# A change to a kernel

A Trainium2 kernel in Tile. Each change is traced through the code before it is run; then its result is given, and at the end why.

## The inputs

From the reference program:

~~~python
D_MODEL = 2048
BATCH = 1
SEQ = 256
DEPTH = 1
HEAD_DIM = 128
ROPE_DIM = HEAD_DIM // 4
ROPE_THETA = 500000.0
BLK = 128
RMS_EPS = 1e-6
DIL_GROUPS = ((128, 1), (512, 4), (2048, 16))
N_DIL_GROUPS = len(DIL_GROUPS)
DIL_HEADS = 4
DIL_WIDTH = N_DIL_GROUPS * DIL_HEADS * HEAD_DIM
DIL_OUT = DIL_HEADS * HEAD_DIM
DIFF_HEADS = 4
DIFF_QK = DIFF_HEADS * 2 * HEAD_DIM
DIFF_OUT = DIFF_HEADS * 2 * HEAD_DIM
IN_SPLITS = (DIL_WIDTH, DIL_WIDTH, DIL_WIDTH, DIFF_QK, DIFF_QK, DIFF_OUT, D_MODEL, D_MODEL)
D_IN = sum(IN_SPLITS)
D_FF = 5632
kernel_name = 'hybrid_dilated_diff_macaron_layer'
_drawn_inputs = setup_inputs
def setup_inputs(seed: int = 0) -> dict:
    key = jax.random.key(seed)
    ks = jax.random.split(key, 32)
    f32 = jnp.float32
    def dense(k, fan_in, fan_out):
        return jax.random.normal(k, (DEPTH, fan_in, fan_out), f32) * fan_in ** -0.5
    def gain(k, n):
        return 1.0 + 0.02 * jax.random.normal(k, (DEPTH, n), f32)
    def small(k, n):
        return 0.1 * jax.random.normal(k, (DEPTH, n), f32)
    x = jax.random.normal(ks[0], (BATCH, SEQ, D_MODEL), f32)
    positions = (jnp.arange(SEQ, dtype=jnp.int32)[None, :]
                 + jax.random.randint(ks[1], (BATCH, 1), 0, 1024, dtype=jnp.int32))
    return {
        'x': x,
        'positions': positions,
        'ffn1_norm': gain(ks[2], D_MODEL),
        'ffn1_w_gate': dense(ks[3], D_MODEL, D_FF),
        'ffn1_w_up': dense(ks[4], D_MODEL, D_FF),
        'ffn1_w_down': dense(ks[5], D_FF, D_MODEL),
        'mix_norm': gain(ks[6], D_MODEL),
        'w_in': dense(ks[7], D_MODEL, D_IN),
        'dil_q_norm': gain(ks[8], HEAD_DIM),
        'dil_k_norm': gain(ks[9], HEAD_DIM),
        'diff_q_norm': gain(ks[10], HEAD_DIM),
        'diff_k_norm': gain(ks[11], HEAD_DIM),
        'diff_lq1': small(ks[12], HEAD_DIM),
        'diff_lk1': small(ks[13], HEAD_DIM),
        'diff_lq2': small(ks[14], HEAD_DIM),
        'diff_lk2': small(ks[15], HEAD_DIM),
        'diff_subln': gain(ks[16], 2 * HEAD_DIM),
        'w_dil_branch': dense(ks[17], DIL_OUT, D_MODEL),
        'w_diff_branch': dense(ks[18], DIFF_OUT, D_MODEL),
        'w_out': dense(ks[19], D_MODEL, D_MODEL),
        'ffn2_norm': gain(ks[20], D_MODEL),
        'ffn2_w_gate': dense(ks[21], D_MODEL, D_FF),
        'ffn2_w_up': dense(ks[22], D_MODEL, D_FF),
        'ffn2_w_down': dense(ks[23], D_FF, D_MODEL),
    }
def setup_inputs(seed=0):
    import zlib
    import numpy as np
    out = dict(_drawn_inputs(seed))
    spreads = {}
    factors = {'ffn1_norm': 5.712,
     'mix_norm': 4.023,
     'dil_q_norm': 30.072,
     'dil_k_norm': 29.239,
     'diff_q_norm': 6.834,
     'diff_k_norm': 7.088,
     'diff_subln': 49.703,
     'ffn2_norm': 25.91}
    for name, (base, spread) in spreads.items():
        noise = np.random.default_rng([zlib.crc32(name.encode()), seed]).standard_normal(out[name].shape)
        drawn = base * np.exp(spread * noise) if base else spread * noise
        out[name] = jnp.asarray(drawn.astype(out[name].dtype))
    for name, factor in factors.items():
        out[name] = (out[name] * factor).astype(out[name].dtype)
    return out
~~~

## The kernel

This version passes the check below.

~~~python
import heapq
import itertools
import math
from contextlib import ExitStack
import concourse.bass as bass
import concourse.tile as tile
from concourse import mybir
from concourse.masks import make_identity
from concourse._compat import with_exitstack
F32 = mybir.dt.float32
F32R = mybir.dt.float32r
I32 = mybir.dt.int32
AF = mybir.ActivationFunctionType
ALU = mybir.AluOpType
AX = mybir.AxisListType
PSUM = bass.MemoryType.PSUM
P = 128
NT = 2
S = P * NT
D = 2048
KD = D // P
FF = 5632
KF = FF // P
CH = 512
LEAD = 56
BLOCK_WAIT = 8
GRP = 2
RAW_BUFS = 4
SPL_BUFS = 5
FFN_SPL = 0
FFN_RAW = 2
WINO = (3, 5)
WINO_DOWN = (3, 6)
HALVES = (6, 5)
DIL_G, DIL_H = 3, 4
DIFF_H = 4
ROPE = 32
EPS = 1e-6
SCALE = P ** -0.5
NEG = -1.0e30
LAM_INIT = 0.8 - 0.6 * math.exp(0.0)
INV_FREQ = [float.fromhex(s) for s in (
    '0x1.0p+0', '0x1.c2ef76p-2', '0x1.8d275ep-3', '0x1.5dc95ap-4', '0x1.341190p-5', '0x1.0f5386p-6',
    '0x1.ddee9cp-8', '0x1.a4ee40p-9', '0x1.72ba44p-10', '0x1.46831ap-11', '0x1.1f91f0p-12',
    '0x1.fa8b84p-14', '0x1.be2188p-15', '0x1.88ec22p-16', '0x1.5a0f4ep-17', '0x1.30c94ep-18')]
TWO_PI = (6.25, 17.0 / 512.0, -19.0 * 2.0 ** -20)
TWO_PI_REST = 2.0 * math.pi - sum(TWO_PI)
MAGIC = 12582912.0
@with_exitstack
def hybrid_layer_kernel(ctx: ExitStack, tc: tile.TileContext, a: dict, out: bass.AP):
    nc = tc.nc
    const = ctx.enter_context(tc.tile_pool(name="const", bufs=1))
    small = ctx.enter_context(tc.tile_pool(name="small", bufs=4))
    wraw = ctx.enter_context(tc.tile_pool(name="wraw", bufs=RAW_BUFS))
    wspl = ctx.enter_context(tc.tile_pool(name="wspl", bufs=SPL_BUFS))
    work = ctx.enter_context(tc.tile_pool(name="work", bufs=1))
    dram = ctx.enter_context(tc.tile_pool(name="dram", bufs=2, space=bass.MemoryType.DRAM))
    ps_mm = ctx.enter_context(tc.tile_pool(name="ps_mm", bufs=4, space=PSUM))
    ps_tr = ctx.enter_context(tc.tile_pool(name="ps_tr", bufs=2, space=PSUM))
    ps_s = ctx.enter_context(tc.tile_pool(name="ps_s", bufs=1, space=PSUM))
    groups = 0
    last_hi = last_lo = None
    later = []
    serial = itertools.count()
    def defer(wait, fn):
        heapq.heappush(later, (groups + wait, next(serial), fn))
    def tick():
        nonlocal groups
        groups += 1
        while later and later[0][0] <= groups:
            heapq.heappop(later)[2]()
    def flush():
        while later:
            heapq.heappop(later)[2]()
    more_spl = []
    more_raw = []
    spl_turn, raw_turn = itertools.count(), itertools.count()
    def raw_tile():
        pool = wraw
        if more_raw and next(raw_turn) % (RAW_BUFS + FFN_RAW) >= RAW_BUFS:
            pool = more_raw[0]
        return pool.tile([P, GRP, CH], F32, name="raw")
    def split_tiles():
        pool = wspl
        if more_spl and next(spl_turn) % (SPL_BUFS + FFN_SPL) >= SPL_BUFS:
            pool = more_spl[0]
        return pool.tile([P, GRP, CH], F32R, name="w_hi"), pool.tile([P, GRP, CH], F32R, name="w_lo")
    def parts(src, n=GRP):
        nonlocal last_hi, last_lo
        hi, lo = split_tiles()
        last_hi = nc.scalar.activation(hi[:, :n], src, AF.Copy)
        last_lo = nc.vector.tensor_tensor(lo[:, :n], src, hi[:, :n].bitcast(F32), op=ALU.subtract)
        return hi, lo
    def weight_groups(w, n0, nk):
        nonlocal last_hi, last_lo
        for k0 in range(0, nk, GRP):
            raw = raw_tile()
            hi, lo = split_tiles()
            step = 1 if groups == 0 else GRP
            for g in range(0, GRP, step):
                ks = slice(g, g + step)
                nc.sync.dma_start(raw[:, ks], w[(k0 + g) * P:(k0 + g + step) * P, n0:n0 + CH]
                                  .rearrange("(k p) n -> p k n", p=P))
                last_hi = nc.scalar.activation(hi[:, ks], raw[:, ks], AF.Copy)
                last_lo = nc.vector.tensor_tensor(lo[:, ks], raw[:, ks], hi[:, ks].bitcast(F32), op=ALU.subtract)
            yield k0, hi, lo
    def linear(w, n0, xh, xl, nk, ahead=None):
        ps = [ps_mm.tile([P, CH], F32, name="mm") for _ in range(NT)]
        for k0, hi, lo in weight_groups(w, n0, nk):
            if ahead is not None and k0:
                ahead(k0 // GRP)
            for kk in range(GRP):
                k = k0 + kk
                if ahead is not None and k == 1:
                    ahead(0)
                for t in range(NT):
                    sl = slice(t * P, (t + 1) * P)
                    nc.tensor.matmul(ps[t], xh[:, k, sl], hi[:, kk], start=k == 0, stop=False)
                    nc.tensor.matmul(ps[t], xh[:, k, sl], lo[:, kk], start=False, stop=False)
                    nc.tensor.matmul(ps[t], xl[:, k, sl], hi[:, kk], start=False, stop=k == nk - 1)
            tick()
        return ps
    def three(ps, xs, ws, start, stop):
        (h, l), (wh, wl) = xs, ws
        nc.tensor.matmul(ps, h, wh, start=start, stop=False)
        nc.tensor.matmul(ps, h, wl, start=False, stop=False)
        nc.tensor.matmul(ps, l, wh, start=False, stop=stop)
    def sums_of_x(pool, pairs, xh, xl, name):
        sx = {}
        for u in pairs:
            f = raw_tile()
            x, sm = f[:, 0].rearrange("p (k s) -> p k s", s=S), f[:, 1].rearrange("p (i m) -> p i m", m=P)
            nc.vector.tensor_tensor(x, xh[:, 2 * u:2 * u + 2].bitcast(F32), xl[:, 2 * u:2 * u + 2].bitcast(F32),
                                    op=ALU.add)
            a00, a01, a10, a11 = x[:, 0, :P], x[:, 1, :P], x[:, 0, P:], x[:, 1, P:]
            nc.vector.tensor_tensor(sm[:, 0], a10, a11, op=ALU.add)
            nc.vector.tensor_tensor(sm[:, 1], sm[:, 0], a00, op=ALU.subtract)
            nc.vector.tensor_tensor(sm[:, 2], a10, a00, op=ALU.subtract)
            nc.vector.tensor_tensor(sm[:, 3], a01, sm[:, 1], op=ALU.subtract)
            h, l = pool.tile([P, 4, P], F32R, name=f"{name}_h{u}"), pool.tile([P, 4, P], F32R, name=f"{name}_l{u}")
            nc.scalar.activation(h, sm, AF.Copy)
            nc.vector.tensor_tensor(l, sm, h.bitcast(F32), op=ALU.subtract)
            sx[u] = h, l
        return sx
    roles = itertools.count()
    def two_chunks(cols, xh, xl, nk, sx, tmp):
        four = [ps_mm.tile([P, CH], F32, name="mm") for _ in range(4)]
        def other():
            tr = [ps_tr.tile([P, 2, S], F32, name="tr").rearrange("p a b -> p (a b)") for _ in range(2)]
            sc = ps_s.tile([P, 2, CH], F32, name="s")
            return [*tr, sc[:, 0], sc[:, 1]]
        (c00, c01, c10, c11), (p1, p5, p6, p7) = (four, other()) if next(roles) % 2 else (other(), four)
        c = ((c00, c01), (c10, c11))
        e, u2, x, y = (tmp.tile([P, CH], F32, name=n) for n in ("e", "u2", "x", "y"))
        nu, first_sum, last_sum = nk // 2, min(sx), max(sx)
        for u in range(nu):
            raw = []
            for w, n0 in cols:
                r = raw_tile()
                nc.sync.dma_start(r, w[2 * u * P:(2 * u + 2) * P, n0:n0 + CH].rearrange("(k p) n -> p k n", p=P))
                raw.append(r)
            op = lambda k, t: (xh[:, 2 * u + k, t * P:(t + 1) * P], xl[:, 2 * u + k, t * P:(t + 1) * P])
            if u not in sx:
                for i in range(2):
                    hi, lo = parts(raw[i])
                    for k in range(2):
                        for t in range(NT):
                            three(c[t][i], op(k, t), (hi[:, k], lo[:, k]), u == 0 and k == 0, u == nu - 1 and k == 1)
                    tick()
                continue
            st, sp = u == first_sum, u == last_sum
            sm = lambda i: (sx[u][0][:, i], sx[u][1][:, i])
            part = lambda hl, k: (hl[0][:, k], hl[1][:, k])
            (b00, b10), (b01, b11) = ([r[:, k] for k in range(2)] for r in raw)
            b = parts(raw[0])
            three(p1, op(0, 0), part(b, 0), st, sp)
            three(c00, op(1, 0), part(b, 1), False, False)
            b = parts(raw[1][:, 1:], 1)
            three(c01, sm(3), part(b, 0), False, False)
            nc.vector.tensor_tensor(b00, b01, b00, op=ALU.subtract)
            nc.vector.tensor_tensor(b01, b01, b11, op=ALU.subtract)
            nc.vector.tensor_tensor(b11, b11, b00, op=ALU.subtract)
            nc.vector.tensor_tensor(b10, b10, b11, op=ALU.subtract)
            tick()
            b = parts(raw[0])
            three(p5, sm(0), part(b, 0), st, sp)
            three(c10, op(1, 1), part(b, 1), False, False)
            b = parts(raw[1])
            three(p7, sm(2), part(b, 0), st, sp)
            three(p6, sm(1), part(b, 1), st, sp)
            tick()
            if sp:
                nc.scalar.activation(e, p1, AF.Copy)
                nc.vector.tensor_tensor(u2, p6, e, op=ALU.add)
                nc.vector.tensor_tensor(x, p5, u2, op=ALU.add)
                nc.vector.tensor_tensor(u2, p7, u2, op=ALU.add)
                nc.vector.tensor_tensor(y, p7, x, op=ALU.add)
        for acc, p in ((e, c00), (u2, c10), (x, c01), (y, c11)):
            nc.vector.tensor_tensor(acc, p, acc, op=ALU.add)
        return (e, x), (u2, y)
    last_pow = []
    def rsqrt_mean(ss, n, cols):
        v = small.tile([P, cols], F32, name=f"rv{cols}")
        nc.vector.tensor_scalar(v, ss, 1.0 / n, EPS, op0=ALU.mult, op1=ALU.add)
        r = small.tile([P, cols], F32, name=f"rr{cols}")
        last_pow.append(nc.gpsimd.tensor_tensor(r, v, mhalf[:, :cols], op=ALU.pow))
        return r
    def split(hi, lo, src, gain=None):
        if gain is None:
            nc.scalar.activation(hi, src, AF.Copy)
            nc.vector.tensor_tensor(lo, src, hi.bitcast(F32), op=ALU.subtract)
        else:
            nc.scalar.activation(hi, src, AF.Copy, scale=gain)
            nc.vector.scalar_tensor_tensor(lo, src, gain, hi.bitcast(F32), op0=ALU.mult, op1=ALU.subtract)
    def to_kmajor(srcs, xh, xl, k0, gains=None):
        for h in range(srcs[0].shape[-1] // (2 * P)):
            tr = ps_tr.tile([P, 2, S], F32, name="tr")
            for b in range(2):
                c = (2 * h + b) * P
                for t in range(NT):
                    nc.tensor.transpose(tr[:, b, t * P:(t + 1) * P], srcs[t][:, c:c + P], ident)
            k = k0 + 2 * h
            if gains is None:
                split(xh[:, k:k + 2], xl[:, k:k + 2], tr)
            else:
                for b in range(2):
                    split(xh[:, k + b], xl[:, k + b], tr[:, b], gains[:, k + b:k + b + 1])
    def turn_blocks(srcs, pool, x=None):
        r = pool.tile([P, 4, NT, 4, 32], F32, name="turned")
        for t in range(NT):
            nc.vector.transpose(r[:, :, t], srcs[t].rearrange("p (kt i q) -> p q kt i", i=32, q=4))
        d = dram.tile([4, P, NT * P], F32, name="blocks")
        nc.gpsimd.dma_start(d.rearrange("a (i q) x -> (a i) q x", q=4), r.rearrange("p q t kt j -> p q (t kt j)"))
        if x is None:
            x = pool.tile([P, 4, NT, 4, 32], F32, name="moved")
        nc.gpsimd.dma_start(x.rearrange("p a t kt j -> p a (t kt j)"), d.rearrange("a p x -> p a x"))
        return x
    def split_blocks(x, xh, xl, k0, gains=None):
        for t in range(NT):
            h, l = (y[:, k0:k0 + 4, t * P:(t + 1) * P].rearrange("p kt (a j) -> p kt a j", j=32) for y in (xh, xl))
            src = x[:, :, t].rearrange("p a kt j -> p kt a j")
            if gains is None:
                split(h, l, src)
            else:
                for kt in range(4):
                    split(h[:, kt], l[:, kt], src[:, kt], gains[:, k0 + kt:k0 + kt + 1])
    def sum_squares(ss, n, src):
        junk = work.tile([P, CH], F32, name="junk")
        nc.scalar.activation(junk, src, AF.Square, accum_out=ss[:, n:n + 1])
    def total(ss):
        tot = small.tile([P, 1], F32, name="tot")
        nc.vector.reduce_sum(tot, ss, axis=AX.X)
        return tot
    xpool = tc.tile_pool(name="xpool", bufs=1, side="right")
    xs = xpool.__enter__().tile([P, NT, D], F32, name="xs")
    x_mid = dram.tile([NT, P, D], F32, name="x_mid", bufs=1)
    xv = a["x"][0].rearrange("(t p) d -> p t d", p=P)
    ident = const.tile([P, P], F32, name="ident")
    make_identity(nc, ident)
    mhalf = const.tile([P, 8], F32, name="mhalf")
    nc.vector.memset(mhalf, -0.5)
    table = const.tile([P, 1], F32, name="table")
    nc.scalar.activation(table, mhalf[:, :1], AF.Silu)
    def gain_columns(names, name):
        n = sum(a[k].shape[1] for k in names) // P
        graw = const.tile([n, P], F32, name=name + "_raw")
        n = 0
        for k in names:
            m = a[k].shape[1] // P
            nc.scalar.dma_start(graw[n:n + m], a[k][0].rearrange("(k p) -> k p", p=P))
            n += m
        ps = ps_tr.tile([P, 2, S], F32, name="tr")
        nc.tensor.transpose(ps[:, 0, :n], graw, ident[:n, :n])
        cols = const.tile([P, n], F32, name=name)
        nc.vector.tensor_copy(cols, ps[:, 0, :n])
        return cols
    xh = const.tile([P, LEAD + KD * S], F32R, name="xh")[:, LEAD:].rearrange("p (k s) -> p k s", s=S)
    xl = const.tile([P, KD * S + P - LEAD], F32R, name="xl")[:, :KD * S].rearrange("p (k s) -> p k s", s=S)
    g1 = gain_columns(["ffn1_norm"], "g1")
    def load_x(i):
        if i < KD // 2:
            if i in (0, 1, 2, 4):
                piece = slice(i * 2 * P, max(2 * i, 1) * 2 * P)
                nc.sync.dma_start(xs[:, :, piece], xv[:, :, piece])
            cols = slice(i * 2 * P, (i + 1) * 2 * P)
            to_kmajor([xs[:, t, cols] for t in range(NT)], xh, xl, 2 * i, g1)
    load_x(0)
    def first_norm():
        ss = [small.tile([P, D // CH], F32, name="ss4") for _ in range(NT)]
        with tc.issue_after(last_hi.ins):
            for n in range(D // CH):
                for t in range(NT):
                    sum_squares(ss[t], n, xs[:, t, n * CH:(n + 1) * CH])
        return [rsqrt_mean(total(ss[t]), D, 1) for t in range(NT)]
    def ffn(wg, wu, wd, norm, done, ahead=None):
        with tc.tile_pool(name="act", bufs=1) as apool, tc.tile_pool(name="actw", bufs=1) as aw, \
                tc.tile_pool(name="actb", bufs=1) as bp, tc.tile_pool(name="acts", bufs=1) as sxp, \
                tc.tile_pool(name="actt", bufs=FFN_RAW) as wt, ExitStack() as spl:
            more_raw.append(wt)
            more_spl.append(spl)
            ah = apool.tile([P, 4 * HALVES[0], S], F32R, name="ah")
            al = apool.tile([P, 4 * HALVES[0], S], F32R, name="al")
            j = 0
            for half, count in enumerate(HALVES):
                down = wd[j * CH:(j + count) * CH]
                for i in range(count):
                    if j == 0:
                        ps = linear(wg, 0, xh, xl, KD, ahead)
                        rs = norm()
                        sg = [aw.tile([P, CH], F32, name=n) for n in ("e", "u2")]
                        for t in range(NT):
                            nc.scalar.activation(sg[t], ps[t], AF.Silu, scale=rs[t])
                        up = linear(wu, 0, xh, xl, KD)
                        sx = sums_of_x(sxp, WINO, xh, xl, "sx")
                    else:
                        out = two_chunks(((wg, j * CH), (wu, j * CH)), xh, xl, KD, sx, aw)
                        sg, up = [o[0] for o in out], [o[1] for o in out]
                        for t in range(NT):
                            nc.scalar.activation(sg[t], sg[t], AF.Silu, scale=rs[t])
                    for t in range(NT):
                        nc.vector.scalar_tensor_tensor(sg[t], up[t], rs[t], sg[t], op0=ALU.mult, op1=ALU.mult)
                    x = turn_blocks(sg, bp)
                    defer(BLOCK_WAIT, lambda x=x, i=i: split_blocks(x, ah, al, 4 * i))
                    j += 1
                sd = sums_of_x(sxp, WINO_DOWN, ah, al, "sd")
                for n in range(0, D // CH, 2):
                    if half and n == D // CH - 2:
                        break
                    y = two_chunks([(down, (n + c) * CH) for c in range(2)], ah, al, 4 * count, sd, aw)
                    for c in range(2):
                        (done if half else part)(n + c, [o[c] for o in y], bp)
                for n in range(D // CH - 2 if half else D // CH, D // CH):
                    done(n, linear(down, n * CH, ah, al, 4 * count), bp)
            more_spl.clear()
            more_raw.clear()
    def part(n, ps, _):
        cols = slice(n * CH, (n + 1) * CH)
        for t in range(NT):
            nc.vector.scalar_tensor_tensor(xs[:, t, cols], ps[t], 0.5, xs[:, t, cols], op0=ALU.mult, op1=ALU.add)
    def residual(n, ps, scale, gains, ss, pool, keep=None):
        cols = slice(n * CH, (n + 1) * CH)
        for t in range(NT):
            nc.vector.scalar_tensor_tensor(xs[:, t, cols], ps[t], scale, xs[:, t, cols],
                                           op0=ALU.mult, op1=ALU.add)
        src = [xs[:, t, cols] for t in range(NT)]
        if keep is not None:
            nc.sync.dma_start(keep.rearrange("t p d -> p t d")[:, :, cols], xs[:, :, cols])
        def turn():
            x = turn_blocks(src, pool)
            defer(BLOCK_WAIT, lambda: split_blocks(x, xh, xl, 4 * n, gains))
        def squares():
            for t in range(NT):
                sum_squares(ss[t], n, src[t])
        if n < D // CH - 1:
            defer(1, turn)
        else:
            defer(2, lambda: to_kmajor(src, xh, xl, 4 * n, gains))
        defer(3, squares)
    H = ROPE // 2
    mask = const.tile([P, DIL_G, S], F32, name="mask")
    dmask = const.tile([P, S], F32, name="dmask")
    cosb = const.tile([P, NT, ROPE], F32, name="cosb")
    sinb = const.tile([P, NT, ROPE], F32, name="sinb")
    qkg = const.tile([P, 4, P], F32, name="qkg")
    neg_lam = const.tile([P, 1], F32, name="neg_lam")
    def masks():
        both = work.tile([P, 2, P], I32, name="junk")
        di, dm = both[:, 0], both[:, 1]
        nc.gpsimd.iota(di, pattern=[[-1, P]], base=0, channel_multiplier=1)
        nc.vector.tensor_scalar(mask[:, 0, P:], di, 0.0, None, op0=ALU.is_lt)
        nc.vector.tensor_scalar(mask[:, 0, :P], di, 0.0, None, op0=ALU.is_gt)
        for g, r in ((1, 4), (2, 16)):
            nc.vector.tensor_scalar(dm, di, r - 1, None, op0=ALU.bitwise_and)
            nc.vector.tensor_scalar(mask[:, g, :P], dm, 0.0, None, op0=ALU.not_equal)
            nc.vector.tensor_tensor(mask[:, g, P:], mask[:, g, :P], mask[:, 0, P:], op=ALU.max)
        nc.vector.tensor_scalar(mask, mask, NEG, None, op0=ALU.mult)
        nc.vector.memset(dmask[:, :P], 0.0)
        nc.vector.tensor_copy(dmask[:, P:], mask[:, 0, P:])
    def rotary():
        posf = const.tile([P, NT], F32, name="posf")
        nc.vector.tensor_copy(posf, pos)
        freq = const.tile([P, H], F32, name="freq")
        for i, f in enumerate(INV_FREQ):
            nc.vector.memset(freq[:, i:i + 1], f)
        ang = const.tile([P, NT, H], F32, name="ang")
        turns = const.tile([P, NT, H], F32, name="turns")
        for t in range(NT):
            nc.vector.tensor_scalar(ang[:, t], freq, posf[:, t:t + 1], None, op0=ALU.mult)
        nc.vector.tensor_scalar(turns, ang, 1.0 / (2.0 * math.pi), MAGIC, op0=ALU.mult, op1=ALU.add)
        nc.vector.tensor_scalar(turns, turns, -MAGIC, None, op0=ALU.add)
        for part in (*TWO_PI, TWO_PI_REST):
            nc.vector.scalar_tensor_tensor(ang, turns, -part, ang, op0=ALU.mult, op1=ALU.add)
        aabs = turns
        nc.vector.scalar_tensor_tensor(aabs, ang, -1.0, ang, op0=ALU.mult, op1=ALU.max)
        hpi = const.tile([P, 1], F32, name="hpi")
        nc.vector.memset(hpi, math.pi / 2.0)
        sh = const.tile([P, NT, H], F32, name="sh")
        chf = const.tile([P, NT, H], F32, name="chf")
        nc.scalar.activation(sh, ang, AF.Sin, scale=0.5)
        nc.scalar.activation(chf, aabs, AF.Sin, scale=-0.5, bias=hpi)
        nc.vector.scalar_tensor_tensor(sinb[:, :, H:], sh, 2.0, chf, op0=ALU.mult, op1=ALU.mult)
        nc.vector.tensor_scalar(sinb[:, :, :H], sinb[:, :, H:], -1.0, None, op0=ALU.mult)
        nc.vector.tensor_tensor(sh, sh, sh, op=ALU.mult)
        for i in range(2):
            nc.vector.tensor_scalar(cosb[:, :, i * H:(i + 1) * H], sh, -2.0, 1.0, op0=ALU.mult, op1=ALU.add)
    pos = const.tile([P, NT], I32, name="pos")
    lam_in = []
    def table_loads():
        with tc.issue_after(last_pow[-1].ins):
            small_loads()
    def small_loads():
        for i, n in enumerate(("dil_q_norm", "dil_k_norm", "diff_q_norm", "diff_k_norm")):
            nc.gpsimd.dma_start(qkg[:, i], a[n].to_broadcast([P, P]))
        lq = work.tile([P, 4, P], F32, name="junk")
        for i, n in enumerate(("diff_lq1", "diff_lk1", "diff_lq2", "diff_lk2")):
            nc.gpsimd.dma_start(lq[:, i], a[n].to_broadcast([P, P]))
        lam_in.append(lq)
        with nc.allow_non_contiguous_dma(reason="256 positions"):
            nc.gpsimd.dma_start(pos, a["positions"].rearrange("b (t p) -> p (b t)", p=P))
    def head_gains():
        lq = lam_in[0]
        le = const.tile([P, 2], F32, name="le")
        for i in range(2):
            nc.vector.tensor_tensor(lq[:, 2 * i], lq[:, 2 * i], lq[:, 2 * i + 1], op=ALU.mult)
            nc.vector.reduce_sum(le[:, i:i + 1], lq[:, 2 * i], axis=AX.X)
        nc.scalar.activation(le, le, AF.Exp)
        nc.vector.tensor_tensor(neg_lam, le[:, 1:2], le[:, 0:1], op=ALU.subtract)
        nc.vector.tensor_scalar(neg_lam, neg_lam, -LAM_INIT, None, op0=ALU.add)
    later_gains = []
    def other_gains():
        cols = gain_columns(["mix_norm", "ffn2_norm", "diff_subln"], "g2")
        gsub = const.tile([P, 2], F32, name="gsub")
        nc.vector.tensor_scalar(gsub, cols[:, 2 * KD:], 1.0 - LAM_INIT, None, op0=ALU.mult)
        later_gains.extend((cols[:, :KD], cols[:, KD:2 * KD], gsub))
    defer(20, other_gains)
    def pinned(fn):
        with tc.issue_after(last_hi.ins), tc.issue_after(last_lo.ins):
            fn()
    defer(34, table_loads)
    defer(28, lambda: pinned(masks))
    defer(40, lambda: pinned(rotary))
    defer(48, lambda: pinned(head_gains))
    ss = [small.tile([P, D // CH], F32, name="ss4") for _ in range(NT)]
    ffn(a["ffn1_w_gate"][0], a["ffn1_w_up"][0], a["ffn1_w_down"][0], first_norm,
        lambda n, ps, pool: residual(n, ps, 0.5, later_gains[0], ss, pool, x_mid), lambda g: load_x(g + 1))
    rstd = []
    mix_ss = ss
    w_in = a["w_in"][0]
    o_dq, o_dk, o_dv = 0, 1536, 3072
    o_fq, o_fk, o_fv = 4608, 5632, 6656
    o_ga, o_gb = 7680, 9728
    first = linear(w_in, o_fq, xh, xl, KD)
    xpool.__exit__(None, None, None)
    mix = ExitStack()
    midc = mix.enter_context(tc.tile_pool(name="midc", bufs=1))
    midw_pool = tc.tile_pool(name="midw", bufs=1)
    midw = midw_pool.__enter__()
    oa_h = midc.tile([P, DIL_H, S], F32R, name="oa_h")
    oa_l = midc.tile([P, DIL_H, S], F32R, name="oa_l")
    ob_h = midc.tile([P, 2 * DIFF_H, S], F32R, name="ob_h")
    ob_l = midc.tile([P, 2 * DIFF_H, S], F32R, name="ob_l")
    def qk_chunk(c0, gain, dst, is_key, ps=None):
        ps = ps or linear(w_in, c0, xh, xl, KD)
        if not rstd:
            rstd.extend(rsqrt_mean(total(mix_ss[t]), D, 1) for t in range(NT))
        q = midw.tile([P, NT, 4, P], F32, name="q")
        sq = work.tile([P, CH], F32, name="junk")
        for t in range(NT):
            qt = q[:, t].rearrange("p h d -> p (h d)")
            nc.scalar.activation(qt, ps[t], AF.Copy, scale=rstd[t])
            s4 = small.tile([P, 4], F32, name="s4")
            sq = work.tile([P, CH], F32, name="junk")
            nc.scalar.activation(sq, qt, AF.Square)
            nc.vector.reduce_sum(s4, sq.rearrange("p (h d) -> p h d", d=P), axis=AX.X)
            r4 = rsqrt_mean(s4, P, 4)
            for h in range(4):
                nc.vector.scalar_tensor_tensor(q[:, t, h], q[:, t, h], r4[:, h:h + 1], qkg[:, gain],
                                               op0=ALU.mult, op1=ALU.mult)
            ra = midw.tile([P, 4, ROPE], F32, name="ra", bufs=2)
            rb = midw.tile([P, 4, ROPE], F32, name="rb", bufs=2)
            cb = cosb[:, t, None, :].to_broadcast([P, 4, ROPE])
            nc.vector.tensor_tensor(ra, q[:, t, :, :ROPE], cb, op=ALU.mult)
            for i in range(2):
                sb = sinb[:, t, None, i * H:(i + 1) * H].to_broadcast([P, 4, H])
                nc.vector.tensor_tensor(rb[:, :, i * H:(i + 1) * H], q[:, t, :, (1 - i) * H:(2 - i) * H], sb,
                                        op=ALU.mult)
            nc.vector.tensor_tensor(q[:, t, :, :ROPE], ra, rb, op=ALU.add)
        src = [q[:, t].rearrange("p h d -> p (h d)") for t in range(NT)]
        if is_key:
            turn_blocks(src, midw, dst)
        else:
            x = q.rearrange("p t h (a j) -> p (t h a j)", j=32).rearrange("p (a t h j) -> p a t h j", a=4, t=NT, h=4)
            turn_blocks(src, midw, x)
            def arrange():
                for t in range(NT):
                    nc.scalar.activation(dst[:, :, t * P:(t + 1) * P].rearrange("p h (a j) -> p h a j", j=32),
                                         x[:, :, t].rearrange("p a h j -> p h a j"), AF.Copy)
            defer(BLOCK_WAIT - 2, arrange)
    def all_keys(k, c, h, nt):
        return k[:, c, :, :nt, h].rearrange("p a t j -> p t a j")
    def keys_out(ps):
        return ps.rearrange("p (t a j) -> p t a j", a=4, j=32)
    def v_chunk(c0, dst, n0):
        ps = linear(w_in, c0, xh, xl, KD)
        for t in range(NT):
            nc.scalar.activation(dst[:, t, n0:n0 + CH], ps[t], AF.Copy, scale=rstd[t])
    def keys(t):
        return (t + 1) * P
    fpool = tc.tile_pool(name="fpool", bufs=1, side="right")
    fp = fpool.__enter__()
    fq = fp.tile([P, 2 * DIFF_H, S], F32, name="fq")
    fk = fp.tile([P, 2, 4, NT, 4, 32], F32, name="fk")
    fv = fp.tile([P, NT, 2 * P * DIFF_H], F32, name="fv")
    for i in range(2):
        qk_chunk(o_fq + i * CH, 2, fq[:, 4 * i:4 * i + 4], False, None if i else first)
        qk_chunk(o_fk + i * CH, 3, fk[:, i], True)
        v_chunk(o_fv + i * CH, fv, i * CH)
    def diff_head(h):
        prs = []
        def scores(t):
            n = keys(t)
            ps = ps_s.tile([P, 2, CH], F32, name="s")
            pr = midw.tile([P, 2, S], F32, name="pr", bufs=2)
            den = small.tile([P, 2], F32, name="den")
            nm = small.tile([P, 2], F32, name="nm")
            for c in range(2):
                i, hh = divmod(2 * h + c, 4)
                nc.tensor.matmul(keys_out(ps[:, c, :n]), fq[:, 2 * h + c, t * P:(t + 1) * P],
                                 all_keys(fk, i, hh, t + 1),
                                 start=True, stop=True)
            for c in range(2):
                nc.vector.scalar_tensor_tensor(pr[:, c, :n], ps[:, c, :n], SCALE, dmask[:, S - n:],
                                               op0=ALU.mult, op1=ALU.add)
            nc.vector.tensor_reduce(nm, pr[:, :, :n], axis=AX.X, op=ALU.max, negate=True)
            for c in range(2):
                nc.scalar.activation(pr[:, c, :n], pr[:, c, :n], AF.Exp, bias=nm[:, c:c + 1],
                                     accum_out=den[:, c:c + 1])
            rd = small.tile([P, 2], F32, name="rd")
            nc.vector.reciprocal(rd, den)
            nc.vector.tensor_tensor(rd[:, 1:2], rd[:, 1:2], neg_lam, op=ALU.mult)
            nc.vector.tensor_scalar(pr[:, 0, :n], pr[:, 0, :n], rd[:, 0:1], None, op0=ALU.mult)
            nc.vector.scalar_tensor_tensor(pr[:, 0, :n], pr[:, 1, :n], rd[:, 1:2], pr[:, 0, :n],
                                           op0=ALU.mult, op1=ALU.add)
            prs.append(pr)
        def turn():
            aT = ps_tr.tile([P, 2, S], F32, name="tr")
            for t in range(NT):
                for kt in range(t + 1):
                    nc.tensor.transpose(aT[:, kt, t * P:(t + 1) * P], prs[t][:, 0, kt * P:(kt + 1) * P], ident)
            at = midw.tile([P, 2, S], F32, name="at", bufs=2)
            nc.scalar.activation(at[:, 0], aT[:, 0], AF.Copy)
            nc.scalar.activation(at[:, 1, P:], aT[:, 1, P:], AF.Copy)
            prs.append(at)
        def values():
            at = prs[2]
            on = midw.tile([P, NT, 2 * P], F32, name="on", bufs=1)
            for t in range(NT):
                po = ps_s.tile([P, 2, CH], F32, name="s")
                for kt in range(t + 1):
                    nc.tensor.matmul(po[:, 0, :2 * P], at[:, kt, t * P:(t + 1) * P],
                                     fv[:, kt, h * 2 * P:(h + 1) * 2 * P], start=kt == 0, stop=kt == t)
                so = small.tile([P, 1], F32, name="so")
                nc.scalar.activation(on[:, t], po[:, 0, :2 * P], AF.Square, accum_out=so)
                ro = rsqrt_mean(so, 2 * P, 1)
                nc.scalar.activation(on[:, t], po[:, 0, :2 * P], AF.Copy, scale=ro)
            prs.append(on)
        def turn_out():
            on = prs[3]
            tr = ps_tr.tile([P, 2, S], F32, name="tr")
            for b in range(2):
                for t in range(NT):
                    nc.tensor.transpose(tr[:, b, t * P:(t + 1) * P], on[:, t, b * P:(b + 1) * P], ident)
            for b in range(2):
                split(ob_h[:, 2 * h + b], ob_l[:, 2 * h + b], tr[:, b], later_gains[2][:, b:b + 1])
        return (0, lambda: scores(0)), (2, lambda: scores(1)), (5, turn), (7, values), (10, turn_out)
    for h in range(DIFF_H):
        for wait, stage in diff_head(h):
            defer(8 + 14 * h + wait, stage)
    dpool = tc.tile_pool(name="dpool", bufs=1)
    dp = dpool.__enter__()
    dq = dp.tile([P, DIL_G * DIL_H, S], F32, name="dq")
    dk = dp.tile([P, DIL_G, 4, NT, DIL_H, 32], F32, name="dk")
    dv = dp.tile([P, NT, DIL_G * DIL_H * P], F32, name="dv")
    for g in range(DIL_G):
        qk_chunk(o_dq + g * CH, 0, dq[:, 4 * g:4 * g + 4], False)
        qk_chunk(o_dk + g * CH, 1, dk[:, g], True)
        v_chunk(o_dv + g * CH, dv, g * CH)
    flush()
    fpool.__exit__(None, None, None)
    def dil_head(h):
        prs = []
        pts = []
        po = []
        def scores(t):
            n = keys(t)
            ps = ps_s.tile([P, 2, CH], F32, name="s")
            pf = ps.rearrange("p a b -> p (a b)")[:, :DIL_G * n].rearrange("p (g n) -> p g n", n=n)
            for g in range(DIL_G):
                nc.tensor.matmul(keys_out(pf[:, g]), dq[:, 4 * g + h, t * P:(t + 1) * P], all_keys(dk, g, h, t + 1),
                                 start=True, stop=True, skip_group_check=True)
            pr = midw.tile([P, DIL_G, S], F32, name="pr", bufs=2)
            pv = pr.rearrange("p g n -> p (g n)")[:, :DIL_G * n].rearrange("p (g n) -> p g n", n=n)
            nc.vector.scalar_tensor_tensor(pv, pf, SCALE, mask[:, :, S - n:], op0=ALU.mult, op1=ALU.add)
            nm = small.tile([P, 1], F32, name="nm1")
            nc.vector.tensor_reduce(nm, pv, axis=AX.XY, op=ALU.max, negate=True)
            den = small.tile([P, 1], F32, name="den1")
            nc.scalar.activation(pv, pv, AF.Exp, bias=nm, accum_out=den)
            rd = small.tile([P, 1], F32, name="rd1")
            nc.vector.reciprocal(rd, den)
            nc.vector.tensor_scalar(pv, pv, rd, None, op0=ALU.mult)
            prs.append(pv)
        def turn(g):
            tr = ps_tr.tile([P, 2, S], F32, name="tr")
            for t in range(NT):
                for kt in range(t + 1):
                    nc.tensor.transpose(tr[:, kt, t * P:(t + 1) * P], prs[t][:, g, kt * P:(kt + 1) * P], ident)
            pt = midw.tile([P, 2, S], F32, name="at", bufs=2)
            nc.scalar.activation(pt[:, 0], tr[:, 0], AF.Copy)
            nc.scalar.activation(pt[:, 1, P:], tr[:, 1, P:], AF.Copy)
            pts.append(pt)
        def values(g):
            if g == 0:
                po.append(ps_tr.tile([P, 2, S], F32, name="tr"))
            o, pt = po[0], pts[g]
            col = (4 * g + h) * P
            nc.tensor.matmul(o[:, 0, :S], dv[:, 0, col:col + P], pt[:, 0], start=g == 0, stop=False)
            nc.tensor.matmul(o[:, 0, P:S], dv[:, 1, col:col + P], pt[:, 1, P:], start=False,
                             stop=g == DIL_G - 1)
            if g == DIL_G - 1:
                split(oa_h[:, h], oa_l[:, h], o[:, 0, :S])
        return ((0, lambda: scores(0)), (1, lambda: scores(1)), (3, lambda: turn(0)),
                (4, lambda: (values(0), turn(1))), (5, lambda: (values(1), turn(2))), (6, lambda: values(2)))
    for h in range(DIL_H):
        for wait, stage in dil_head(h):
            defer(2 + 5 * h + wait, stage)
    gpool = tc.tile_pool(name="gpool", bufs=1, side="right")
    gp = gpool.__enter__()
    sig = gp.tile([P, NT, D], F32, name="sig")
    for n in range(D // CH):
        ps = linear(w_in, o_ga + n * CH, xh, xl, KD)
        for t in range(NT):
            nc.scalar.activation(sig[:, t, n * CH:(n + 1) * CH], ps[t], AF.Sigmoid, scale=rstd[t])
    flush()
    dpool.__exit__(None, None, None)
    midw_pool.__exit__(None, None, None)
    ypool = tc.tile_pool(name="ypool", bufs=1)
    yp = ypool.__enter__()
    yh = yp.tile([P, KD, S], F32R, name="yh")
    yl = yp.tile([P, KD, S], F32R, name="yl")
    ywpool = tc.tile_pool(name="yw", bufs=2)
    yw = ywpool.__enter__()
    ybpool = tc.tile_pool(name="yb", bufs=1)
    yb = ybpool.__enter__()
    for n in range(D // CH):
        ps = linear(w_in, o_gb + n * CH, xh, xl, KD)
        sgb = []
        for t in range(NT):
            z = yw.tile([P, CH], F32, name="z")
            nc.scalar.activation(z, ps[t], AF.Sigmoid, scale=rstd[t])
            sgb.append(z)
        pa = linear(a["w_dil_branch"][0], n * CH, oa_h, oa_l, DIL_H)
        ys = [yw.tile([P, CH], F32, name="y") for _ in range(NT)]
        def dil_part(n=n, pa=pa, ys=ys):
            for t in range(NT):
                nc.vector.tensor_tensor(ys[t], pa[t], sig[:, t, n * CH:(n + 1) * CH], op=ALU.mult)
        defer(2, dil_part)
        pb = linear(a["w_diff_branch"][0], n * CH, ob_h, ob_l, 2 * DIFF_H)
        def diff_part(pb=pb, ys=ys, sgb=sgb):
            for t in range(NT):
                nc.vector.tensor_tensor(sgb[t], pb[t], sgb[t], op=ALU.mult)
                nc.vector.tensor_tensor(ys[t], ys[t], sgb[t], op=ALU.add)
        defer(1, diff_part)
        def turn_y(n=n, ys=ys):
            if n < D // CH - 1:
                x = turn_blocks(ys, yb)
                defer(BLOCK_WAIT - 2, lambda: split_blocks(x, yh, yl, 4 * n))
            else:
                defer(1, lambda: to_kmajor(ys, yh, yl, 4 * n))
        defer(2, turn_y)
    gpool.__exit__(None, None, None)
    xpool = ctx.enter_context(tc.tile_pool(name="xpool2", bufs=1, side="right"))
    xs = xpool.tile([P, NT, D], F32, name="xs")
    nc.sync.dma_start(xs, x_mid.rearrange("t p d -> p t d"))
    ss = [small.tile([P, D // CH], F32, name="ss4") for _ in range(NT)]
    for n in range(D // CH):
        ps = linear(a["w_out"][0], n * CH, yh, yl, KD)
        residual(n, ps, 1.0, later_gains[1], ss, yb)
    ybpool.__exit__(None, None, None)
    ywpool.__exit__(None, None, None)
    ypool.__exit__(None, None, None)
    mix.close()
    ov = out[0].rearrange("(t p) d -> t p d", p=P)
    def finish(n, ps, _):
        cols = slice(n * CH, (n + 1) * CH)
        for t in range(NT):
            nc.vector.scalar_tensor_tensor(xs[:, t, cols], ps[t], 0.5, xs[:, t, cols], op0=ALU.mult, op1=ALU.add)
            nc.sync.dma_start(ov[t][:, cols], xs[:, t, cols])
    ffn(a["ffn2_w_gate"][0], a["ffn2_w_up"][0], a["ffn2_w_down"][0],
        lambda: [rsqrt_mean(total(ss[t]), D, 1) for t in range(NT)], finish)
_INS = ['x', 'positions', 'ffn1_norm', 'ffn1_w_gate', 'ffn1_w_up', 'ffn1_w_down', 'mix_norm', 'w_in',
        'dil_q_norm', 'dil_k_norm', 'diff_q_norm', 'diff_k_norm', 'diff_lq1', 'diff_lk1', 'diff_lq2',
        'diff_lk2', 'diff_subln', 'w_dil_branch', 'w_diff_branch', 'w_out', 'ffn2_norm', 'ffn2_w_gate',
        'ffn2_w_up', 'ffn2_w_down']
def kernel(**inputs):
    import numpy as _np
    import concourse.bacc as _bacc
    import concourse.tile as _tile
    from concourse import mybir as _mybir
    from concourse.bass_utils import run_bass_kernel_spmd as _run
    nc = _bacc.Bacc("TRN2", target_bir_lowering=False, num_devices=1)
    arrays, aps = {}, {}
    for name in _INS:
        arr = _np.ascontiguousarray(inputs[name])
        arrays[f"in_{name}_dram"] = arr
        aps[name] = nc.dram_tensor(f"in_{name}_dram", arr.shape, _mybir.dt.from_np(arr.dtype),
                                   kind="ExternalInput").ap()
    out = nc.dram_tensor("out_0_dram", (1, S, D), F32, kind="ExternalOutput").ap()
    with _tile.TileContext(nc, schedule_with_timeline_sim=True) as tc:
        hybrid_layer_kernel(tc, aps, out)
    r = _run(nc, [arrays], core_ids=[0])
    return r.results[0]["out_0_dram"]
~~~

## The check

Each version is built for the chip and then run in the instruction-level simulator with its race detector on. The run must end, and the outputs must be finite and agree with the reference within bounds. A version can fail by a data race, a semaphore race, a deadlock, NaN or inf, wrong values, a read of memory that it has not written, or a refusal by the build. The simulator fills memory that was never written with NaN and refuses most reads of bytes that still belong to an earlier tile. Tile gives a tile its slot at its first write; tiles of one tag take their slots in the order in which the code first writes them, while other ready work may be reordered; a deadlock over slots is found when the kernel is built. The race detector takes semaphore waits and drains, with what follows from them, as order. Queue order serves between TensorE's matmuls and transposes, except in the row-tile case below; on another engine it does not order a compute instruction's write after an earlier compute instruction's read, whatever the distance. It also counts as data races, when nothing orders them, two engines on one PSUM bank and 32-partition quadrant, reads included; two matmuls from different row tiles of one tiling mode into one bank and quadrant; and two Pool instructions in which different Q7 cores both read or both write the same 16 partitions, the cores being counted from each operand's start partition. A wait on an engine's compute instruction covers its earlier compute instructions. Most reads of SBUF or PSUM bytes last written under another tensor's name are refused, padding included.

## Change 1, to the kernel above

~~~diff
--- before.py
+++ after.py
@@ -225,15 +225,16 @@
             else:
                 for b in range(2):
                     split(xh[:, k + b], xl[:, k + b], tr[:, b], gains[:, k + b:k + b + 1])
-    def turn_blocks(srcs, pool, x=None):
+    def turn_blocks(srcs, pool, x=None, queue=None):
+        queue = queue or nc.sync
         r = pool.tile([P, 4, NT, 4, 32], F32, name="turned")
         for t in range(NT):
             nc.vector.transpose(r[:, :, t], srcs[t].rearrange("p (kt i q) -> p q kt i", i=32, q=4))
         d = dram.tile([4, P, NT * P], F32, name="blocks")
-        nc.gpsimd.dma_start(d.rearrange("a (i q) x -> (a i) q x", q=4), r.rearrange("p q t kt j -> p q (t kt j)"))
+        queue.dma_start(d.rearrange("a (i q) x -> (a i) q x", q=4), r.rearrange("p q t kt j -> p q (t kt j)"))
         if x is None:
             x = pool.tile([P, 4, NT, 4, 32], F32, name="moved")
-        nc.gpsimd.dma_start(x.rearrange("p a t kt j -> p a (t kt j)"), d.rearrange("a p x -> p a x"))
+        queue.dma_start(x.rearrange("p a t kt j -> p a (t kt j)"), d.rearrange("a p x -> p a x"))
         return x
     def split_blocks(x, xh, xl, k0, gains=None):
         for t in range(NT):
@@ -319,7 +320,7 @@
                             nc.scalar.activation(sg[t], sg[t], AF.Silu, scale=rs[t])
                     for t in range(NT):
                         nc.vector.scalar_tensor_tensor(sg[t], up[t], rs[t], sg[t], op0=ALU.mult, op1=ALU.mult)
-                    x = turn_blocks(sg, bp)
+                    x = turn_blocks(sg, bp, queue=nc.gpsimd)
                     defer(BLOCK_WAIT, lambda x=x, i=i: split_blocks(x, ah, al, 4 * i))
                     j += 1
                 sd = sums_of_x(sxp, WINO_DOWN, ah, al, "sd")
@@ -651,13 +652,15 @@
     yw = ywpool.__enter__()
     ybpool = tc.tile_pool(name="yb", bufs=1)
     yb = ybpool.__enter__()
+    ysum_pool = tc.tile_pool(name="ysum", bufs=1)
+    ysum = ysum_pool.__enter__()
+    sx = sums_of_x(ysum, WINO, xh, xl, "sx")
     for n in range(D // CH):
-        ps = linear(w_in, o_gb + n * CH, xh, xl, KD)
-        sgb = []
-        for t in range(NT):
-            z = yw.tile([P, CH], F32, name="z")
-            nc.scalar.activation(z, ps[t], AF.Sigmoid, scale=rstd[t])
-            sgb.append(z)
+        if n % 2 == 0:
+            zs = two_chunks([(w_in, o_gb + (n + c) * CH) for c in range(2)], xh, xl, KD, sx, ysum)
+        sgb = [z[n % 2] for z in zs]
+        for t in range(NT):
+            nc.scalar.activation(sgb[t], sgb[t], AF.Sigmoid, scale=rstd[t])
         pa = linear(a["w_dil_branch"][0], n * CH, oa_h, oa_l, DIL_H)
         ys = [yw.tile([P, CH], F32, name="y") for _ in range(NT)]
         def dil_part(n=n, pa=pa, ys=ys):
@@ -682,9 +685,13 @@
     xs = xpool.tile([P, NT, D], F32, name="xs")
     nc.sync.dma_start(xs, x_mid.rearrange("t p d -> p t d"))
     ss = [small.tile([P, D // CH], F32, name="ss4") for _ in range(NT)]
+    sy = sums_of_x(ysum, WINO, yh, yl, "sx")
     for n in range(D // CH):
-        ps = linear(a["w_out"][0], n * CH, yh, yl, KD)
+        if n == 0:
+            zs = two_chunks([(a["w_out"][0], c * CH) for c in range(2)], yh, yl, KD, sy, ysum)
+        ps = [z[n] for z in zs] if n < 2 else linear(a["w_out"][0], n * CH, yh, yl, KD)
         residual(n, ps, 1.0, later_gains[1], ss, yb)
+    ysum_pool.__exit__(None, None, None)
     ybpool.__exit__(None, None, None)
     ywpool.__exit__(None, None, None)
     ypool.__exit__(None, None, None)
~~~

### Trace

1. The hunks, in order.
 - `turn_blocks` gains `queue`, defaulting to `nc.sync`. Both DMAs (turned → `blocks` in DRAM, `blocks` → x) leave the Pool queue unless told otherwise.
 - `ffn` passes `queue=nc.gpsimd`. The callers that move to sync are `residual`, `qk_chunk` and `turn_y`.
 - New pool `ysum` (bufs=1, left side) holds `sx_h3, sx_l3, sx_h5, sx_l5, e, u2, x, y`. Tag `z` in `yw` goes.
 - The gate-b loop runs `two_chunks` at n = 0 and 2 in place of four `linear` calls. It uses tags `mm`, `tr`, `s` (all 8 PSUM banks).
 - Before the w_out loop, `sy = sums_of_x(ysum, WINO, yh, yl, "sx")`. Column chunks 0 and 1 come from one `two_chunks`, 2 and 3 from `linear`. `ysum` is closed first.

2. Queue change. The two DMAs are plain float32 copies, with neither cast nor accumulate, so SP may issue them; the Trainium skill's DMA page puts plain transfers on SP/ACT. That page also says the same queue does not order a DMA that reads what an earlier one wrote. Here the second reads tile `d` written by the first, so Tile derives the dependency and a wait on the completion semaphore. The `r` write side keeps partitions in dim 0, as before. Could the weight loads sharing the SP queue form a cycle? Each pair is traced after the transposes it needs, and the splits that need its result come later. This closes as an order that exists.

3. Space during the y phase, in bytes per partition, small tiles padded to 32.
 - const: xh 16608, xl 16672, mask 3072, dmask 1024, qkg 2048, ident 512, two gain raws 1024, gain columns 224 and gsub 32, cosb and sinb 512, the rest about 800; about 42528.
 - small: 14 tags × 4 × 32 = 1792. wraw 16384. wspl 40960. work 2048.
 - midc: 2×4096 + 2×8192 = 24576. ypool 32768. yw: `y` only, 4096. yb 8192.
 - ysum: four sums of 2048 plus four [P, CH] of 2048 = 16384.
 - Right side: sig, then xs, 16384.
 - Total 206112 against about 208 KiB = 212992. It fits with about 6.7 KiB over. The pools close in stack order: ysum, yb, yw, ypool.

4. Gate-b use of `two_chunks`. `xh`/`xl` are complete well before. `sums_of_x` for u=3 and 5 reads xh[:,6:8] and xh[:,10:12], written by ffn1's `residual`. The result `(e, x), (u2, y)` is indexed by t, then by column chunk. So `z[n % 2]` gives e,u2 for even n and x,y for odd n, matching `cols`. Row scale `rstd[t]` is still applied in the Sigmoid. Correct.

5. Are e, u2, x, y (bufs=1) rewritten while still wanted? The n=2 call first writes `e` at u=5. The last readers of the earlier set are in `diff_part` for n=1, deferred by 1, so it is emitted at the first `tick()` of u=0 in the n=2 call. For w_out the readers are in `diff_part` of n=3, also emitted at the first tick of u=0. `turn_y` reads `ys`, not these. Closed.

6. PSUM roles. ffn1 calls `two_chunks` 10 times for blocks j=1..10, 2 times for the first half's down projection and once for the second (n=2 breaks): 13 calls, roles 0..12. Gate-b gets 13 and 14, w_out gets 15. For role 14 the `tr` tiles are accumulators from u=0 on. The work deferred then (`diff_part`, `turn_y` and `split_blocks` of n=1) uses no PSUM. For role 15, `c` is the `mm` tiles and p1, p5 are the `tr` tiles, first written at u=3.

7. Does the deferred `to_kmajor` for n=3 deadlock against w_out's `tr` tiles? Let G3 be `groups` after the last `pb`. `diff_part` runs at G3+1, `turn_y` at G3+2, which defers `to_kmajor` by 1: G3+3, the first tick of u=1. Its `tr` tiles are written and evacuated before p1 is first written at u=3. They feed yh[:,12:16], read at u=6 and 7. No cycle, because the parity is odd.

8. `sy` reads yh. Who writes the bytes first? `sums_of_x` does `nc.vector.tensor_tensor(x, xh[:, 2 * u:2 * u + 2]...` with yh for u=3 (k=6,7) and u=5 (k=10,11). Chunk n of y fills k = 4n..4n+3, so k=6,7 come from n=1 and k=10,11 from n=2.
 - n=1: `turn_y` is deferred by 2 past its `pb`, its `split_blocks` by 6 more. The n=2 `two_chunks` alone gives 16 ticks, so it is emitted during that call. Good.
 - n=2: let G be `groups` after its `pb`. `defer(2, turn_y)` is due at G+2. In n=3 there is no `two_chunks`, since `n % 2` is 1, and the former `linear` with its 8 ticks is gone. `pa` has nk=4: ticks G+1, G+2. At G+2 `turn_y` runs `turn_blocks` and `defer(BLOCK_WAIT - 2, ...)`, that is 8−2=6, due at G+8.
 - `pb` has nk=8: 4 ticks, G+3 to G+6. The loop ends at G+6.

9. Is there a flush between? After the loop come `gpool.__exit__`, xpool2, the `xs` load, `ss`, then `sy = sums_of_x(...)`. None ticks or calls `flush()`. So at G+6 the `split_blocks` for n=2 is still in `later`; it is emitted at G+8, the second tick of u=0 in w_out's `two_chunks`. The read of yh[:,10:12] and yl[:,10:12] is therefore traced before any write to those columns.

10. Could scheduling save it? Tile takes dependencies from the traced order: the read comes first and the later write waits on it. Reordering cannot put the write ahead. yh itself has a slot, since columns 0..7 are written earlier. Columns 10 and 11 hold either never-written bytes or bytes of earlier tiles, as dpool and midw were freed just before ypool opened. In both cases the read is of bytes this tile has not written.

11. Remaining places. In the w_out `two_chunks`, ordinary u=4 reads k=8,9, written at G+8 before that code; u=6,7 are covered in step 7. `residual` with SBUF tiles as `ps` is legal for VectorE. In the mix part, `turn_blocks` into `dst` and `x` has legal operands. The `sx` tags reused by `sy` were last read in the n=2 call, already traced.

12. Weighing. Space fits, roles avoid the deadlock, and the gate-b arithmetic is right. The one fault is certain on every schedule: the sums for u=5 of `sy` read yh and yl columns 10..11, whose split is due two ticks later. The forecast is a refused read of unwritten or stale bytes, ahead of any NaN reaching an output.

Verdict before the run: it reads memory that it has not written, or goes out of bounds (chance of passing: 3 in 100).

### Result

The version read memory that it had not written, or went out of bounds.

~~~text
RuntimeError: Attempt to read data for sbuf tensor yh_9732 (id: 1779) accessed memory that's potentially conflicting with
  - al_138 (line 303, id: 24)
  - pr_9395 (line 602, id: 1723)
~~~

## Trying a fix

Step 9 found this fault. The message's `yh` is the tile whose columns 10 and 11 `sy` sums early; `al` and `pr` are earlier tiles whose bytes it covers. The repair tried here is to trace `split_blocks` for n=2 before those sums.

~~~diff
--- before.py
+++ after.py
@@ -686,4 +686,5 @@
     nc.sync.dma_start(xs, x_mid.rearrange("t p d -> p t d"))
     ss = [small.tile([P, D // CH], F32, name="ss4") for _ in range(NT)]
+    flush()
     sy = sums_of_x(ysum, WINO, yh, yl, "sx")
     for n in range(D // CH):
~~~

`flush()` empties `later`: `diff_part` for n=3, `turn_y`, the `to_kmajor` it defers, and `split_blocks` for n=2 are all traced before `sy`, so all 16 columns of `yh` and `yl` have writers. No space is added, and the `tr` tiles of `to_kmajor` still precede p1. The remaining risk is later: w_out's residuals for n=0 and n=1 both turn at one tick through single-buffered `moved`, now on the sync queue, and ffn2 starts with role 16. Chance of passing: 84 in 100.

The patched version passed the check.

The run confirms that tracing the split for n=2 before `sy` removes the refused read, and that the feared second faults did not appear; it was not run on a chip. The patch cures the fault and keeps every hunk of the change. `flush()` also traces n=3's transposes ahead of w_out's first matmuls, so it gives up that interleaving. Another place is `turn_y`: a delay of 4 instead of `BLOCK_WAIT - 2` would trace the split at G+6.

## Why change 1 failed

The deciding rule, no read of bytes that still belong to an earlier tile, is the checker's. Dependencies follow traced order, so the writer has to be traced before the reader. Before the change, the gate-b `linear` of the last y chunk ticked 8 times, which brought the split out inside that call, ahead of every w_out read. A chip would be harmed too (not run): by the code, stale values enter the sums for w_out's first two column chunks.

The trace in hindsight. The forecast before the first run was right. Steps 8 and 9 decided it, and their tick counts hold when recounted, as do step 3's 206112 bytes and step 6's 13 calls in the first `ffn`.

Step 6 is false where it says the work deferred in role 14 "uses no PSUM": `diff_part` of n = 1 reads `pb[t]`, an `mm` PSUM tile. It is traced at the first tick of u = 0, while that role's `mm` products are first written at u = 3, so the conclusion stands.

The result settles step 10's doubt: the bytes belonged to earlier tiles. The patched version passed, in line with steps 3 and 7, which found room and no cycle.

To carry over. When a change shortens a loop whose results are written by deferred callbacks counted in ticks, recount the ticks up to each new early read. Check that the callback writing those columns is traced before it.
